# A change to a kernel

A Trainium2 kernel in Tile. Each change is traced through the code before it is run; then its result is given, and at the end why.

## The inputs

From the reference program:

~~~python
D_MODEL = 1024
BATCH = 1
SEQ = 256
DEPTH = 1
N_META = 16
DN_HEADS = 4
DN_HEAD_DIM = 128
DN_WIDTH = DN_HEADS * DN_HEAD_DIM
DN_CONV = 4
DN_CHUNK = 64
SB_HEADS = 8
SB_HEAD_DIM = 64
SB_WIDTH = SB_HEADS * SB_HEAD_DIM
SB_BLOCK = 128
N_BRANCH = 2
IN_COLS = 4 * DN_WIDTH + 2 * DN_HEADS + 3 * SB_WIDTH + N_BRANCH * D_MODEL
SPLIT_POINTS = [3 * DN_WIDTH, 4 * DN_WIDTH, 4 * DN_WIDTH + DN_HEADS, 4 * DN_WIDTH + 2 * DN_HEADS,
                4 * DN_WIDTH + 2 * DN_HEADS + 3 * SB_WIDTH]
COL_DN_V0 = 2 * DN_WIDTH
COL_SB_V0 = 4 * DN_WIDTH + 2 * DN_HEADS + 2 * SB_WIDTH
N_GROUPS = 4
EXPERTS_PER_GROUP = 8
TOP_K_IN_GROUP = 2
EXPERT_FF = 256
DEEPNORM_ALPHA = (2.0 * DEPTH) ** 0.25
DEEPNORM_BETA = (8.0 * DEPTH) ** -0.25
LN_EPS = 1e-5
RMS_EPS = 1e-6
DEPTH_2 = 2
N_MIXERS = 3
N_HEADS = 8
HEAD_DIM = D_MODEL // N_HEADS
ROT_DIM = HEAD_DIM // 4
ROPE_THETA = 500000.0
MOBA_BLOCK = 256
MOBA_TOPK = 3
Q_CHUNK = 16
POOL_WINDOWS = (2, 4, 8, 16)
CONV_WIDTH = 3
def setup_inputs(seed=0):
    out = dict(first_inputs(seed))
    for name, value in second_inputs(seed + 1).items():
        if name != "x":
            out[name + "_2"] = value
    return out
def setup_inputs(seed=0):
    import zlib
    import numpy as np
    out = dict(_drawn_inputs(seed))
    spreads = {}
    factors = {'b_gate': 8.0,
     'dn_norm_g': 7.009,
     'router_group_b': 8.0,
     'router_expert_b': 8.0,
     'norm_mix_2': 4.647,
     'norm_final_2': 22.976,
     'norm_mlp_2': 7.479,
     'pool_scale_2': 8.0}
    for name, (base, spread) in spreads.items():
        noise = np.random.default_rng([zlib.crc32(name.encode()), seed]).standard_normal(out[name].shape)
        drawn = base * np.exp(spread * noise) if base else spread * noise
        out[name] = __import__('jax').numpy.asarray(drawn.astype(out[name].dtype))
    for name, factor in factors.items():
        out[name] = (out[name] * factor).astype(out[name].dtype)
    return out
~~~

## The kernel

This version passes the check below. Parts that the changes do not touch are left out, as marked.

~~~python
from contextlib import ExitStack
import numpy as np
import concourse.bass as bass
import concourse.tile as tile
from concourse import mybir
from concourse.bass import ds
from concourse._compat import with_exitstack
F32 = mybir.dt.float32
F32R = mybir.dt.float32r
I32 = mybir.dt.int32
AF = mybir.ActivationFunctionType
OP = mybir.AluOpType
AX = mybir.AxisListType
PSUM = bass.MemoryType.PSUM
D = 1024
SEQ = 256
META = 16
T = META + SEQ
H = 4
# ... lines 20 to 30 stand in the diff
WINDOWS = (2, 4, 8, 16)
def _consts():
    p = np.arange(128)
    i = p[None, :]
    j = p[:, None]
    parts = {}
    parts["ident"] = np.eye(128)
    parts["ones"] = np.ones((128, 128))
    parts["strict"] = np.where(i > j, 1.0, 0.0)
    tri = np.where(i <= j, 0.0, NEG)
    parts["causal"] = np.concatenate([tri, np.zeros((128, 128)), tri], axis=1)
    parts["iota"] = np.broadcast_to(np.arange(32.0) - 1000.0, (128, 32))
    parts["iota8"] = np.broadcast_to(np.arange(8.0), (128, 8))
    parts["rev4"] = np.broadcast_to(4.0 - np.arange(4.0), (128, 4))
    parts["eid"] = np.broadcast_to(np.concatenate([np.arange(32) // 4, np.arange(32) % 4]).astype(float), (128, 64))
    fr = np.float32(500000.0) ** (-np.arange(0, 32, 2, dtype=np.float32) / np.float32(32.0))
    parts["freq"] = np.broadcast_to(fr[None].astype(np.float32), (128, 16))
    parts["nincl"] = np.where(i >= j, 0.0, NEG)
    for s in (1, 2, 4, 8, 16, 32, 64):
        same = (i // (2 * s)) == (j // (2 * s))
# ... lines 51 to 69 left out
    parts["hmask"] = (np.arange(4)[None, :] == j // 32).astype(float)
    off, o = {}, 0
    for n, a in parts.items():
        off[n] = (o, a.shape[1])
        o += a.shape[1]
    arr = np.concatenate([np.asarray(a, np.float32) for a in parts.values()], axis=1)
    return np.ascontiguousarray(arr), off
_CARR, _COFF = _consts()
_NPERM = _COFF["nincl"][0]
def _pool_matrix():
    t = np.arange(SEQ)
    m = np.zeros((128, 4, 272), np.float32)
    for g, w in enumerate(WINDOWS):
        cnt = np.minimum(t + 1, w).astype(np.float32)
        inside = (t[:, None] <= t[None, :]) & (t[:, None] > t[None, :] - w)
        f = np.where(inside, np.float32(1.0) / cnt[None, :], 0.0) - np.eye(SEQ)
# ... lines 86 to 98 left out
_VCOLS = {}
# ... lines 100 to 116 left out
def host_arrays(inp):
# ... lines 118 to 123 left out
    dnh = np.zeros((128, 2), np.float32)
# ... lines 125 to 135 left out
    a["pos"] = np.ascontiguousarray(f["positions_2"].reshape(2, 128).T)
# ... lines 137 to 158 left out
    ab = np.zeros((1024, 36), np.float32)
# ... lines 160 to 167 left out
    wexp = np.empty((8, 12, 128, 4, 512), np.float32)
    wexp[:, :8, :, :, :256] = gt.transpose(0, 2, 3, 1, 4)
    wexp[:, :8, :, :, 256:] = up.transpose(0, 2, 3, 1, 4)
    dn = f["expert_w_down"][0].reshape(8, 4, 2, 128, 2, 512)
    wexp[:, 8:] = dn.transpose(0, 4, 2, 3, 1, 5).reshape(8, 4, 128, 4, 512)
    a["wexp"] = wexp
# ... lines 174 to 179 left out
        return np.concatenate(o, axis=0)
    pw = f["pool_w_2"][0].reshape(4, 2, 128, 2, 128).transpose(2, 0, 3, 1, 4).reshape(1, 128, 2048)
    qkv = xst(f["attn_w_qkv_2"][0]).reshape(6, 2, 128, 2048)[[0, 2, 1, 3, 4, 5]].reshape(12, 128, 2048)
    a["poolm"] = _pool_matrix()
    post = [qkv, pair(wst(f["attn_w_o_2"][0]), 2), mlp(f["mlp_w_up_2"][0], f["mlp_w_down_2"][0]),
            pw, mlp(f["mlp_w_up_2"][1], f["mlp_w_down_2"][1])]
    a["wpost"] = np.ascontiguousarray(np.concatenate(post, axis=0))
    return a
@with_exitstack
def tile_hybrid_block(ctx: ExitStack, tc: tile.TileContext, A, out, dump=None, stop=99):
    nc = tc.nc
    V, S, G, PE = nc.vector, nc.scalar, nc.gpsimd, nc.tensor
    dump = dump or (lambda *a: None)
    perm = ctx.enter_context(tc.tile_pool(name="perm", bufs=1))
# ... lines 194 to 199 stand in the diff
    wsm = perm.tile([128, 576], F32, name="wsm")
    def C(n, p=slice(0, 128)):
        o, w = _COFF[n]
        return cst[p, o:o + w] if o < _NPERM else cpre[p, o - _NPERM:o - _NPERM + w]
    def col(n, i):
        o, _ = _VCOLS[n]
        return colv[:, o + i:o + i + 1]
    def row(n, pool, tag="row"):
        o, w = _ROWS[n]
        t = pool.tile([128, w], F32, tag=tag, name="row_" + n)
        src = A["rowv"]
        nc.sync.dma_start(t, bass.AP(tensor=src.tensor, offset=src.offset + o, ap=[[0, 128], [1, w]]))
        return t
# ... lines 213 to 216 left out
    def split_into(hi, lo, src, sub=None):
        S.copy(hi, src)
        (sub or V).tensor_tensor(lo, src, hi.bitcast(F32), op=OP.subtract)
    class Stream:
        def __init__(self, dram, n_chunks):
            self.dram, self.i, self.n, self.raw, self.q, self.got = dram, 0, n_chunks, [], [], 0
        def load(self, n):
            while self.got < min(n, self.n):
                self.raw.append(load_chunk(self.dram, self.got))
                self.got += 1
        def split(self):
            i, q = divmod(self.i, 2)
            self.i += 1
            if q == 0:
# ... lines 231 to 237 stand in the diff
        def ahead(self):
            while self.i < 2 * self.n and len(self.q) < 2:
                self.split()
        def half(self):
            self.ahead()
            return self.q.pop(0)
    def ws_half(stream, m0, nk, xh, xl, width, fn, newbank):
        wh, wl = stream.half()
        for q in range(8 // nk):
            p = newbank()
            for k in range(nk):
                o = (q * nk + k) * 128
                PE.matmul(p[:, :width], wh[:, o:o + 128], xh[:, k, :], start=k == 0, stop=False)
# ... lines 251 to 265 left out
    def rsqrt(x, shape):
# ... lines 267 to 270 left out
        ti = small.tile([128, n], I32, tag=f"rs_i{n}", name="rs_i")[:P]
        V.tensor_scalar(ti, x.bitcast(I32), 1, None, op0=OP.arith_shift_right)
        V.tensor_scalar(y.bitcast(I32), ti, -1.0, float(0x5F1FFFF9), op0=OP.mult, op1=OP.add)
        V.tensor_tensor(t, y, y, op=OP.mult)
        V.tensor_tensor(t, t, x, op=OP.mult)
        V.scalar_tensor_tensor(z, t, -RS_A, y, op0=OP.add, op1=OP.mult)
        V.tensor_tensor(t, z, z, op=OP.mult)
        V.tensor_tensor(t, t, x, op=OP.mult)
        V.tensor_scalar(y, t, RS_Q[0], RS_Q[1], op0=OP.mult, op1=OP.add)
        V.tensor_tensor(y, y, t, op=OP.mult)
        V.scalar_tensor_tensor(y, y, RS_Q[2], z, op0=OP.add, op1=OP.mult)
        return y
    def rsqrt1(x):
        P = x.shape[0]
        ti = small.tile([128, 1], I32, tag="r1_i", name="r1_i", bufs=4)[:P]
        y, z, t = [small.tile([128, 1], F32, tag=f"r1_{k}", name="r1", bufs=4)[:P] for k in "yzt"]
        V.tensor_scalar(ti, x.bitcast(I32), 1, None, op0=OP.arith_shift_right)
        V.tensor_scalar(y.bitcast(I32), ti, -1.0, float(0x5F1FFFF9), op0=OP.mult, op1=OP.add)
        V.scalar_tensor_tensor(t, y, x, y, op0=OP.mult, op1=OP.mult)
        V.scalar_tensor_tensor(z, t, -RS_A, y, op0=OP.add, op1=OP.mult)
        V.scalar_tensor_tensor(t, z, x, z, op0=OP.mult, op1=OP.mult)
        V.tensor_scalar(y, t, RS_Q[0], RS_Q[1], op0=OP.mult, op1=OP.add)
        V.tensor_tensor(y, y, t, op=OP.mult)
        V.scalar_tensor_tensor(y, y, RS_Q[2], z, op0=OP.add, op1=OP.mult)
# ... lines 295 to 307 left out
    px = ctx.enter_context(ExitStack())
    pre = px.enter_context(tc.tile_pool(name="pre", bufs=1))
    ps = ctx.enter_context(tc.tile_pool(name="ps", bufs=8, space=PSUM))
    mixx = px.enter_context(ExitStack())
    mix = mixx.enter_context(tc.tile_pool(name="mix", bufs=1, side="right"))
    def bank(name="bank"):
        return ps.tile([128, 512], F32, tag="bank", name=name)
    m_sb = pre.tile([16, D], F32, tag="odh", name="m_sb")
    nc.sync.dma_start(m_sb, A["meta"])
    for c in range(2):
        nc.sync.dma_start(h0[:, c, :], A["x"][c * 128:(c + 1) * 128, :])
    nc.sync.dma_start(colv, A["colv"])
    nc.sync.dma_start(cst, A["cst"][:, :_NPERM])
    wpre = Stream(A["wpre"], len(PRE_ORDER) // 2)
    wpre.load(1)
    nc.sync.dma_start(wsm, A["wsm"])
    wpre.load(2)
    cpre = pre.tile([128, _CARR.shape[1] - _NPERM], F32, name="cpre")
    nc.sync.dma_start(cpre, A["cst"][:, _NPERM:])
    wpre.load(3)
    gdn = row("dn_norm_g", pre, "gdn")
    eb = pre.tile([128, 2, D], F32, tag="g1", name="eb")
    for q in range(2):
        src = A["rowv"]
        nc.sync.dma_start(eb[:, q, :], bass.AP(tensor=src.tensor, offset=src.offset + q * D, ap=[[0, 128], [1, D]]))
    ident = C("ident")
    hh = pre.tile([128, 8, T], F32R, tag="hh", name="hh")
    hl = pre.tile([128, 8, T], F32R, tag="hl", name="hl")
    pk = [bank("pk") for _ in range(8)]
    for src, a, n in ((m_sb, 0, 16), (h0[:, 0, :], 16, 128), (h0[:, 1, :], 144, 128)):
        mu, r = ln_stats(src)
        V.tensor_scalar(src, src, mu, r, op0=OP.subtract, op1=OP.mult)
        for k in range(8):
            PE.transpose(pk[k][:, a:a + n], src[:, k * 128:(k + 1) * 128], ident[:n, :n])
# ... lines 342 to 351 left out
    for c in range(2):
        for q in range(2):
            G.tensor_tensor(h0[:, c, :], h0[:, c, :], eb[:, q, :], op=OP.add if q else OP.mult)
# ... lines 355 to 360 left out
    cv = lambda m: (cq, kT, cvv)[m // 4][:, m % 4, :]
    def dn_evac(m, p):
# ... lines 363 to 367 left out
        S.activation(cv(m), ac, AF.Tanh)
        V.scalar_tensor_tensor(cv(m), cv(m), 1.0, ac, op0=OP.add, op1=OP.mult)
# ... lines 370 to 392 left out
    def invert(At, n, levels, nm):
# ... lines 394 to 397 left out
        bc = lambda m: C(m)[:, None, :].to_broadcast([128, n, 128])
        t0 = mix.tile([128, W], F32, tag=f"inv_t{n}", name="inv_t", bufs=2)
        G.tensor_tensor(w3(t0), w3(At), bc("lev1"), op=OP.mult)
# ... lines 401 to 406 left out
        for s in levels:
            last = s == levels[-1]
            Bt = mix.tile([128, W], F32, tag=f"inv_t{n}", name="inv_b", bufs=2)
            G.tensor_tensor(w3(Bt), w3(At), bc(f"lev{s}"), op=OP.mult)
# ... lines 411 to 427 left out
    def delta():
# ... lines 429 to 450 left out
        for i, (a, b) in enumerate(CH):
            p = bank()
            prow.append(p)
            for h in range(4):
                PE.transpose(p[:b - a, HS[h]], kT[:, h, a:b], ident)
            for h in range(4):
                S.activation(junk(b - a), p[:b - a, HS[h]], AF.Square, accum_out=ssk[:b - a, i * 4 + h:i * 4 + h + 1])
# ... lines 458 to 460 left out
        for i, (a, b) in enumerate(CH):
# ... lines 462 to 480 left out
        G.memset(zz, 0.0)
        for q in (0, 32, 96):
            qs = slice(q, q + 4)
            V.tensor_tensor(zz[qs].rearrange("p (h c) -> p h c", c=32)[:, :, :16],
                            C("zmask")[qs].rearrange("p (h c) -> p h c", c=32)[:, :, :16],
                            st[qs, None, 0:16].to_broadcast([4, 4, 16]), op=OP.mult)
        pz = bank()
        PE.matmul(pz[:, 0:128], C("sel3")[:, 1:2].to_broadcast([128, 128]), zz, start=True, stop=True)
        PE.matmul(pz[:, 128:131], zz, C("sel3"), start=True, stop=True)
# ... lines 490 to 492 left out
        V.scalar_tensor_tensor(dm, pz[:, 0:128], mcol[:, 1:2], C("nincl_m"), op0=OP.subtract, op1=OP.add)
        S.activation(dm, dm, AF.Exp)
        V.tensor_tensor(dm, dm, C("strict_m"), op=OP.mult)
        yield
        mk = mix.tile([128, 128], F32, name="mk")
        G.memset(mk, 0.0)
        G.tensor_copy(mk.rearrange("p (h c) -> p h c", c=32)[:, :, :16], kT[:, :, :16])
        edl = mix.tile([128, 2, 4], F32, name="edl")
        di = {}
        for c in range(2):
# ... lines 503 to 509 left out
            for h in range(4):
                V.scalar_tensor_tensor(di[c][:, HS[h]], pd[:, HS[h]], pc[c][:, 32 + h:33 + h], C("nincl"),
# ... lines 512 to 520 left out
        for c in range(2):
            a = META + c * 128
            ds_ = mix.tile([128, 512], F32, tag="inv_u4", name="dstr", bufs=2)
            G.tensor_tensor(v3(ds_), v3(di[c]), C("strict")[:, None, :].to_broadcast([128, 4, 128]), op=OP.mult)
# ... lines 525 to 531 left out
            gens.append(invert(At, 4, (2, 4, 8, 16, 32, 64), f"{c}"))
# ... lines 533 to 542 left out
        for h in range(4):
            sq = mix.tile([128, T], F32, tag="cacc", name="sq", bufs=3)
            S.activation(sq, cq[:, h, :], AF.Square)
            for c in range(2):
                PE.matmul(pn[:, c * 4 + h:c * 4 + h + 1], sq[:, META + c * 128:META + c * 128 + 128],
                          C("ones")[:, 0:1], start=True, stop=True)
        V.tensor_scalar(rq, pn[:, :8], 1e-6, None, op0=OP.add)
        rq = rsqrt(rq, (128, 8))
        V.tensor_scalar(rq, rq, float(128.0 ** -0.5), None, op0=OP.mult)
        yield
        mv_ = mix.tile([128, 128], F32, name="mvt")
        G.memset(mv_, 0.0)
        G.tensor_copy(mv_.rearrange("p (h c) -> p h c", c=32)[:, :, :16], cvv[:, :, :16])
# ... lines 556 to 568 left out
        live = [0, 1, 2]
        while live:
# ... lines 571 to 581 left out
        V.tensor_tensor(v3(vb), vd[:, None, :].to_broadcast([128, 4, 128]),
                        C("hmask")[:, :, None].to_broadcast([128, 4, 128]), op=OP.mult)
# ... lines 584 to 590 left out
        for c in range(2):
# ... lines 592 to 627 left out
            for h in range(4):
                S.activation(junk(128), oraw[:, c, HS[h]], AF.Square, accum_out=ss[:, h:h + 1])
# ... lines 630 to 638 left out
        ofin.append(oraw)
    ofin = []
    def stick(j, sb):
        vrow = mix.tile([128, 3, 128], F32, tag="sbv", name="sbv", bufs=2)
        p = bank()
        for i, (a, b) in enumerate(CH):
# ... lines 645 to 654 left out
        for h in range(2):
            V.scalar_tensor_tensor(zs[:, h, :], zz_[h][:, :416], 0.125, C("sbmask"), op0=OP.mult, op1=OP.add)
        S.activation(e, zs, AF.Abs)
        S.activation(e, e, AF.Exp, scale=-1.0)
        S.activation(e, e, AF.Ln, bias=1.0)
        yield
        V.scalar_tensor_tensor(e, zs, 0.0, e, op0=OP.max, op1=OP.add)
# ... lines 662 to 665 left out
        G.tensor_tensor(zs, zs, e, op=OP.subtract)
# ... lines 667 to 672 left out
        for h in range(2):
            pt = bank()
            for i, a in enumerate((16, 160, 288)):
                PE.transpose(pt[:, HS[i]], zs[:, h, a:a + 128], ident)
            for i, a in enumerate((0, 144)):
# ... lines 678 to 690 left out
    def fill():
        sb = None
        pz2 = [None, None]
        for kind, m in FILL:
            if kind == "sb":
# ... lines 696 to 698 left out
                if m % 3 == 2:
                    sticks.append(stick(m // 3, sb))
            elif kind == "z":
# ... lines 702 to 704 left out
                if m == 3:
                    for c in range(2):
# ... lines 707 to 709 left out
                        G.tensor_tensor(v3(zr[:, c, :]), v3(zr[:, c, :]), gdn[:, None, :].to_broadcast([128, 4, 128]),
# ... lines 711 to 718 left out
    for n, m in enumerate(DN_ORDER):
# ... lines 720 to 722 left out
        if n in DN_STEPS:
            next(M)
    m_on = f_on = True
    while m_on or f_on or sticks:
# ... lines 727 to 730 left out
        if sticks and next(sticks[0], "end") == "end":
            sticks.pop(0)
    oraw = ofin[0]
    for c in range(2):
        V.tensor_tensor(oraw[:, c, :], oraw[:, c, :], zr[:, c, :], op=OP.mult)
        p = bank()
        for h in range(4):
            PE.transpose(p[:, HS[h]], oraw[:, c, HS[h]], ident)
        split_into(odh[:, :, c * 128:(c + 1) * 128], odl[:, :, c * 128:(c + 1) * 128], v3(p))
    mixx.close()
    rowp = ctx.enter_context(tc.tile_pool(name="rowp", bufs=2, side="right", reuse_waits="tile"))
    r2x = ctx.enter_context(ExitStack())
    ring2 = r2x.enter_context(tc.tile_pool(name="ring2", bufs=N_RING2, side="right", reuse_waits="tile"))
    exq = []
# ... lines 745 to 760 stand in the diff
    def sb_evac(m, p):
        V.scalar_tensor_tensor(gT(8 + m), gT(8 + m), 1.0, p[:, :SEQ], op0=OP.add, op1=OP.mult)
    def dn_merge(m, p):
        V.scalar_tensor_tensor(gT(m), gT(m), 1.0, p[:, :SEQ], op0=OP.add, op1=OP.mult)
        G.tensor_tensor(gT(m), gT(m), gT(8 + m), op=OP.add)
        S.activation(mh[:, m, :], gT(m), AF.Copy, scale=0.5)
        V.scalar_tensor_tensor(ml[:, m, :], gT(m), 0.5, mh[:, m, :].bitcast(F32), op0=OP.mult, op1=OP.subtract)
    wpre.ahead()
    for i in range(4):
        prefetch(i // 2)
        ws_half(wpre, 2 * i, 4, osh, osl, SEQ, sb_evac, bank)
    for i in range(4):
        prefetch(2 + i // 2)
        ws_half(wpre, 2 * i, 4, odh, odl, SEQ, dn_merge, bank)
    pw = {}
    for n in range(2):
        pw[n] = [bank(), bank()]
        for k0 in range(0, 8, 2):
            prefetch(4 + n * 4 + k0 // 2)
# ... lines 780 to 786 left out
    def accs():
        return [[bank("acc") for _ in range(2)] for _ in range(2)]
    evac_i = [0]
    def evac(dst, src):
        evac_i[0] += 1
        if evac_i[0] % 2:
            S.copy(dst, src)
        else:
            V.tensor_copy(dst, src)
    def transposed(src, newbank=bank2):
        ps4 = [newbank() for _ in range(4)]
        for c in range(2):
            for k in range(8):
                PE.transpose(ps4[k // 2][:, (k % 2) * 256 + c * 128:(k % 2) * 256 + c * 128 + 128],
                             src[:, c, k * 128:(k + 1) * 128], ident)
        return [ps4[k // 2][:, (k % 2) * 256:(k % 2 + 1) * 256] for k in range(8)]
    def normalise(src, before):
        for c in range(2):
            before(c)
            mu, r = ln_stats(src[:, c, :])
            if c == 0:
                V.tensor_scalar(src[:, c, :], src[:, c, :], mu, r, op0=OP.subtract, op1=OP.mult)
            else:
                nm = small.tile([128, 1], F32, tag="nm", name="nm")
                V.scalar_tensor_tensor(nm, mu, -1.0, r, op0=OP.mult, op1=OP.mult)
                S.activation(src[:, c, :], src[:, c, :], AF.Identity, bias=nm, scale=r)
    def affine(i, dst, src, g, b):
        if i % 2:
            V.tensor_scalar(dst, src, g, b, op0=OP.mult, op1=OP.add)
        else:
            S.activation(dst, src, AF.Identity, bias=b, scale=g)
    mx = ctx.enter_context(ExitStack())
    ring3[0] = mx.enter_context(tc.tile_pool(name="ring3", bufs=N_RING3, reuse_waits="tile"))
    moe = mx.enter_context(tc.tile_pool(name="moe", bufs=1, reuse_waits="tile"))
    rb = row("rb", moe, "rb")
# ... lines 822 to 828 left out
    lT = moe.tile([36, SEQ], F32, name="lT")
# ... lines 830 to 833 left out
    L = moe.tile([128, 2, 36], F32, name="L")
    V.tensor_tensor(L, pl2[:, :72].rearrange("p (c n) -> p c n", n=36),
                    rb[:, None, :].to_broadcast([128, 2, 36]), op=OP.add)
    def rt(shape, name, dt=F32, **kw):
        return moe.tile([128] + shape, dt, name=name, **kw)
    def tt(o, a, b, op):
        V.tensor_tensor(o, a, b, op=op)
    gm = rt([2, 1], "gm")
    V.tensor_reduce(gm, L[:, :, 0:4], axis=AX.X, op=OP.max)
    gd = rt([2, 4], "gd")
    tt(gd, L[:, :, 0:4], gm.to_broadcast([128, 2, 4]), OP.subtract)
    goh = rt([2, 4], "goh")
    V.scalar_tensor_tensor(goh, gd, -(2.0 ** -25), C("rev4")[:, None, :].to_broadcast([128, 2, 4]),
                           op0=OP.is_ge, op1=OP.mult)
    gm2 = rt([2, 1], "gm2")
    V.tensor_reduce(gm2, goh, axis=AX.X, op=OP.max)
    tt(goh, goh, gm2.to_broadcast([128, 2, 4]), OP.is_equal)
    g48 = goh[:, :, :, None].to_broadcast([128, 2, 4, 8])
    sl_ = rt([2, 4, 8], "sl")
    tt(sl_, L[:, :, 4:36].rearrange("p c (g e) -> p c g e", e=8), g48, OP.mult)
    sel = rt([2, 8], "sel")
    V.tensor_reduce(sel, sl_.rearrange("p c g e -> p c e g"), axis=AX.X, op=OP.add)
    top = rt([2, 8], "top")
    tix = rt([2, 8], "tix", mybir.dt.uint32)
# ... lines 858 to 861 left out
    tf = rt([2, 2, 1], "tf")
    V.tensor_copy(tf[:, :, :, 0], tix[:, :, 0:2])
    oh = rt([2, 2, 8], "oh")
    for c in range(2):
        tt(oh[:, c], C("iota8")[:, None, :].to_broadcast([128, 2, 8]), tf[:, c].to_broadcast([128, 2, 8]), OP.is_equal)
    m8 = rt([2, 8], "m8")
    tt(m8, oh[:, :, 0, :], oh[:, :, 1, :], OP.add)
    msk = rt([2, 4, 8], "msk")
# ... lines 870 to 872 left out
    PE.matmul(pr[:, 0:64], C("strict"), msk_, start=True, stop=False)
    PE.matmul(pr[:, 32:64], C("ones"), msk_[:, 0:32], start=False, stop=True)
    rk = rt([2, 32], "rk")
    V.scalar_tensor_tensor(rk.rearrange("p c e -> p (c e)"), msk_, -1000.0, pr[:, :64], op0=OP.mult, op1=OP.add)
    def one_hot(g):
        t = moe.tile([128, 2, 128], F32, tag="G", name="G", bufs=2)
        tt(t.rearrange("p c (e j) -> p c e j", j=CAP), C("iota")[:, None, None, :].to_broadcast([128, 2, 4, CAP]),
           rk[:, :, g * 4:(g + 1) * 4, None].to_broadcast([128, 2, 4, CAP]), OP.is_equal)
# ... lines 881 to 883 left out
    PE.matmul(pc_[:, 0:32], C("ones"), msk_[:, 0:32], start=True, stop=False)
    PE.matmul(pc_[:, 0:32], C("ones"), msk_[:, 32:64], start=False, stop=True)
    ge_ = rt([2, 4], "ge")
    S.activation(ge_, gd, AF.Exp)
    gs = rt([2, 1], "gs")
    V.tensor_reduce(gs, ge_, axis=AX.X, op=OP.add)
    w2 = rt([2, 2, 1], "w2")
    tt(w2[:, :, 1, :], top[:, :, 1:2], top[:, :, 0:1], OP.subtract)
    S.activation(w2[:, :, 1, :], w2[:, :, 1, :], AF.Exp)
    wd = rt([2, 1], "wd")
# ... lines 894 to 899 left out
    cmb = rt([2, 4, 8], "cmb")
    tt(cmb, m8[:, :, None, :].to_broadcast([128, 2, 4, 8]), g48, OP.mult)
    cmb_ = cmb.rearrange("p c g e -> p c (g e)")
    cnt = rt([32], "cnt")
    nb = rt([32], "nb")
    ci = rt([32], "ci")
    cx = rt([32], "cx")
    ctr = rt([1], "ctr")
    n_ext = moe.tile([1, 1], I32, name="n_ext")
    def count_blocks():
        V.tensor_copy(cnt, pc_[:, 0:32])
        V.tensor_scalar(nb, cnt, float(CAP), None, op0=OP.is_gt)
        for m_ in range(2, SEQ // CAP):
# ... lines 913 to 951 stand in the diff
        for k0 in range(0, 8, 4):
            p = bank2()
            for k in range(k0, k0 + 4):
                for c in range(2):
                    PE.matmul(p[:, (k - k0) * 128:(k - k0 + 1) * 128], h0[:, c, k * 128:(k + 1) * 128], Gt[:, c, :],
                              start=c == 0, stop=c == 1)
            for k in range(k0, k0 + 4):
                affine(k, xt[:, k, :], p[:, (k - k0) * 128:(k - k0 + 1) * 128], col("ln1g", k), col("ln1b", k))
        return xt
# ... lines 961 to 968 stand in the diff
        off = rt([32], "xoff")
        V.tensor_scalar(off, cx, ctr, float(CAP), op0=OP.subtract, op1=OP.mult)
        V.tensor_scalar(off, off, float(-CAP), None, op0=OP.add)
        jk = rt([32], "xjk")
        who = rt([2], "xwho")
        for q in range(2):
            V.scalar_tensor_tensor(jk, act, 1.0, C("eid")[:, q * 32:(q + 1) * 32], op0=OP.mult, op1=OP.mult,
                                   accum_out=who[:, q:q + 1])
        whoi = moe.tile([1, 2], I32, name="xwhoi")
# ... lines 978 to 992 stand in the diff
            V.scalar_tensor_tensor(jk, act, 1.0, cmb_[:, c, :], op0=OP.mult, op1=OP.mult, accum_out=s1[:, c, 1:2])
            V.tensor_scalar(gx[:, c, :], C("iota"), s1[:, c, 0:1], None, op0=OP.is_equal)
            V.tensor_scalar(gxc[:, c, :], gx[:, c, :], s1[:, c, 1:2], None, op0=OP.mult)
        px_ = bank2()
        for k in range(8):
# ... lines 998 to 1012 stand in the diff
                w = weights(k // 2)
            PE.matmul(pg[:CAP, :], xx[:, k, :], w[:, (k % 2) * 512:(k % 2 + 1) * 512], start=k == 0, stop=k == 7)
        hid = moe.tile([128, 256], F32, tag="hid", name="xhid", bufs=2)[:CAP]
        S.activation(hid, pg[:CAP, :256], AF.Silu)
        V.tensor_tensor(hid, hid, pg[:CAP, 256:], op=OP.mult)
        pt = bank2()
        for q in range(2):
            PE.transpose(pt[:, q * CAP:(q + 1) * CAP], hid[:, q * 128:(q + 1) * 128], ident[:CAP, :CAP])
        hT = rt([2, CAP], "xhT")
        S.copy(hT.rearrange("p q s -> p (q s)"), pt[:, :2 * CAP])
        for n in range(2):
            ys = moe.tile([128, 512], F32, tag="ys", name="xys", bufs=2)[:CAP]
            w = weights(4 + n)
            py = bank2()
            for q in range(2):
                PE.matmul(py[:CAP, :], hT[:, q, :], w[:, q * 512:(q + 1) * 512], start=q == 0, stop=q == 1)
            S.copy(ys, py[:CAP, :])
# ... lines 1030 to 1035 stand in the diff
        for c in range(2):
            for a in pend:
                scatter(*a, c)
        pend.clear()
# ... lines 1040 to 1049 stand in the diff
        tt(gc.rearrange("p c (e j) -> p c e j", j=CAP), Gt.rearrange("p c (e j) -> p c e j", j=CAP),
           cmb.rearrange("p c g e -> p c (g e)")[:, :, g * 4:(g + 1) * 4, None].to_broadcast([128, 2, 4, CAP]), OP.mult)
        if g + 1 < NG:
            Gt = one_hot(g + 1)
        pg = bank2()
        for k in range(8):
            w = exq.pop(0).rearrange("p (e n) -> p e n", n=512)
            for e in range(4):
                PE.matmul(pg[32 * e:32 * e + 32, :], xt[:, k, 32 * e:32 * e + 32], w[:, e, :], start=k == 0, stop=k == 7)
            prefetch(n_slots)
            if k == 2:
                pP = bank2()
                for c in range(2):
                    PE.transpose(pP[:, c * 128:(c + 1) * 128], gc[:, c, :], ident)
                Pm = moe.tile([128, SEQ], F32, tag="Pm", name="Pm", bufs=2)
                evac(Pm, pP[:, :SEQ])
            if k == 4:
                if ya is None:
                    ya = accs()
                flush()
        hid = moe.tile([128, 256], F32, tag="hid", name="hid", bufs=2)
# ... lines 1071 to 1077 left out
        hT = moe.tile([128, 2, 128], F32, tag="hT", name="hT", bufs=2)
        evac(hT, pt[:, :256].rearrange("p (q s) -> p q s", s=128))
        for n in range(2):
            py = bank2()
            for i in range(2):
                w = exq.pop(0).rearrange("p (e n) -> p e n", n=512)
                for e in range(4):
                    PE.matmul(py[32 * e:32 * e + 32, :], hT[:, i, 32 * e:32 * e + 32], w[:, e, :],
                              start=i == 0, stop=i == 1)
                prefetch(n_slots)
            ys = moe.tile([128, 512], F32, tag="ys", name="ys", bufs=2)
            evac(ys, py)
            pend.append((g, n, Pm, ys))
        if g == NG - 2:
            g1 = row("ln1_g", rowp)
            b1 = row("ln1_b", rowp)
            for c in range(2):
                for t, op in ((g1, OP.mult), (b1, OP.add)):
                    G.tensor_tensor(h0[:, c, :], h0[:, c, :], t, op=op)
    flush()
    def added(c):
        for n in range(2):
            sl = (slice(None), c, slice(n * 512, n * 512 + 512))
            V.scalar_tensor_tensor(h0[sl], h0[sl], ALPHA, ya[c][n], op0=OP.mult, op1=OP.add)
    normalise(h0, added)
# ... lines 1103 to 1108 stand in the diff
        V.scalar_tensor_tensor(xl[:, k, :], x[:, k, :], col(gname, k), xh[:, k, :].bitcast(F32),
                               op0=OP.mult, op1=OP.subtract)
    def parts():
        return (post.tile([128, 8, SEQ], F32R, tag="xh", name="xh"), post.tile([128, 8, SEQ], F32R, tag="xl", name="xl"))
    x = post.tile([128, 8, SEQ], F32, name="x")
    xh, xl = parts()
    pk = transposed(h0)
    for k in range(8):
        affine(k, x[:, k, :], pk[k], col("ln2g", k), col("ln2b", k))
        scaled(x, k, "nmix0", xh, xl)
# ... lines 1119 to 1137 stand in the diff
    atx = ctx.enter_context(ExitStack())
    at = atx.enter_context(tc.tile_pool(name="at", bufs=1, reuse_waits="tile"))
    qkT = [at.tile([128, 8, SEQ], F32, name=n) for n in ("qT", "kTT")]
    vv = at.tile([128, 2, D], F32, name="vv")
    oh_ = at.tile([128, 8, SEQ], F32R, name="oh")
    ol_ = at.tile([128, 8, SEQ], F32R, name="ol")
    SC = float(1.0 / np.sqrt(128.0))
    rs = [None, None]
    def rope_rows(n, pb):
        out_ = []
        for c in range(2):
            r = at.tile([128, 4, 128], F32, tag="qrow", name="qrow", bufs=4)
            S.activation(r.rearrange("p h d -> p (h d)"), pb[c], AF.Copy, scale=rs[c])
            sn = trig[:, 0, c, None, :].to_broadcast([128, 4, 16])
            cs = trig[:, 1, c, None, :].to_broadcast([128, 4, 16])
            t4 = at.tile([128, 4, 4, 16], F32, tag="rot", name="rot", bufs=2)
            x1, x2 = r[:, :, 0:16], r[:, :, 16:32]
            for i_, (u_, v_) in enumerate(((x1, cs), (x2, sn), (x2, cs), (x1, sn))):
# ... lines 1156 to 1158 left out
            out_.append(r)
# ... lines 1160 to 1168 left out
    def scores(h):
# ... lines 1170 to 1173 left out
        V.tensor_tensor(sc, p[:, :384], C("causal"), op=OP.add)
# ... lines 1175 to 1181 left out
        V.tensor_scalar(sc[:, 0:128], sc[:, 0:128], mx_[:, 2:3], None, op0=OP.mult)
        V.tensor_scalar(sc[:, 128:384], sc[:, 128:384], mx_[:, 3:4], None, op0=OP.mult)
        scs[h] = sc
    pts = {}
    def probs(h):
        p = bank4()
        for i_ in range(3):
            PE.transpose(p[:, HS[i_]], scs[h][:, HS[i_]], ident)
        pts[h] = at.tile([128, 384], F32, tag="pT", name="pT", bufs=3)
        evac(pts[h], p[:, :384])
    def values(h):
        hs_ = slice(h * 128, h * 128 + 128)
        po = bank4()
# ... lines 1195 to 1202 stand in the diff
        pb = [bank2(), bank2()]
        for k0 in range(0, 8, 2):
            xs_half(wpost, k0, 8, xh, xl, pb)
            if n == 0 and k0 == 4:
                rs[:] = rstd_columns(acc, bank4)
            if k0 == 2:
                for f in later:
                    f()
                later = []
            if n == 4 and k0 >= 4:
                scores(k0 // 2 - 2)
            if n == 5:
                scores(2 + k0 // 2)
                probs(k0 // 2)
        if n < 4:
            later.append(rope_rows(n, pb))
        else:
            for c in range(2):
                S.activation(vv[:, c, (n - 4) * 512:(n - 3) * 512], pb[c], AF.Copy, scale=rs[c])
    scores(6)
    values(0)
    scores(7)
    values(1)
    for h in range(4, 8):
        probs(h)
        values(h - 2)
    values(6)
    values(7)
    def residual(gname, xh, xl, acc):
# ... lines 1232 to 1241 stand in the diff
    atx.close()
    dump("x1", x)
    if stop <= 3:
        return
    def mlp(xh, xl, acc, after):
        ac = [bank4("acc") for _ in range(4)]
        hb, r2 = {}, []
        def up(g):
            hh_ = post.tile([128, 4, SEQ], F32R, tag="mh", name="mhh", bufs=2)
            hl_ = post.tile([128, 4, SEQ], F32R, tag="ml", name="mhl", bufs=2)
            hb[g] = (hh_, hl_)
            def fn(m, p):
                t = post.tile([128, SEQ], F32, tag="relu", name="relu", bufs=3)
                S.activation(t, p[:, :SEQ], AF.Relu)
                V.tensor_tensor(t, t, t, op=OP.mult)
                split_into(hh_[:, m, :], hl_[:, m, :], t)
            for m in range(4):
                ws_half(wpost, m, 8, xh, xl, SEQ, fn, bank2)
        def tile_of(m, g, k, wh, wl, first, last):
            hh_, hl_ = hb[g]
            ms = slice(m * 128, m * 128 + 128)
            o = ac[m // 2][:, (m % 2) * 256:(m % 2 + 1) * 256]
            PE.matmul(o, wh[:, ms], hh_[:, k, :], start=first, stop=False)
            PE.matmul(o, wl[:, ms], hh_[:, k, :], start=False, stop=False)
# ... lines 1266 to 1272 stand in the diff
            r2.append(t)
        up(0)
        for g in range(8):
            if g < 7:
                up(g + 1)
            if g == 0:
                scale()
            if g < 7:
                for k in range(4):
                    wh, wl = wpost.half()
                    for m in range(8):
                        tile_of(m, g, k, wh, wl, g == 0 and k == 0 and m % 2 == 0, False)
                continue
            for k in range(0, 4, 2):
                ws = [wpost.half(), wpost.half()]
                for m in range(8):
                    for j in range(2):
                        tile_of(m, g, k + j, *ws[j], False, k + j == 3 and m % 2 == 1)
                    if k == 2 and m % 2:
                        t = post.tile([128, 2, SEQ], F32, tag="scaled", name="scaled", bufs=2)
# ... lines 1293 to 1301 stand in the diff
        return
    plx = ctx.enter_context(ExitStack())
    pl_ = plx.enter_context(tc.tile_pool(name="pool", bufs=1, reuse_waits="tile"))
    pmat = pl_.tile([128, 4, 272], F32, name="pmat")
    nc.sync.dma_start(pmat.rearrange("p g t -> p (g t)"), A["poolm"])
    ph = pl_.tile([128, 8, SEQ], F32R, name="ph")
    plo = pl_.tile([128, 8, SEQ], F32R, name="plo")
    rows = pl_.tile([128, 2, D], F32, name="rows")
    pr4 = []
    for kq in range(2):
        for c in range(2):
            p = bank2()
            for k in range(4):
                PE.transpose(p[:, HS[k]], x[:, kq * 4 + k, c * 128:(c + 1) * 128], ident)
            pr4.append((kq, c, p))
    rs = rstd_columns(acc2, bank4)
# ... lines 1318 to 1321 left out
            V.tensor_scalar(rows[:, c, kq * 512:(kq + 1) * 512], p, rs[c], None, op0=OP.mult)
    for g in range(4):
        p = bank2()
        for k in range(2):
            ks = slice((2 * g + k) * 128, (2 * g + k + 1) * 128)
            o = p[:, k * 256:(k + 1) * 256]
            PE.matmul(o[:, 128:256], rows[:, 1, ks], pmat[:, g, 144:272], start=True, stop=False)
            PE.matmul(o[:, 128:144], rows[:, 0, ks], pmat[:, g, 128:144], start=False, stop=True)
            PE.matmul(o[:, 0:128], rows[:, 0, ks], pmat[:, g, 0:128], start=True, stop=True)
        for k in range(2):
            kk = 2 * g + k
            pk_ = p[:, k * 256:(k + 1) * 256]
            S.activation(ph[:, kk, :], pk_, AF.Copy, scale=col("nmix1", kk))
# ... lines 1335 to 1341 stand in the diff
            m = 4 * q + j
            p = bank4()
            for k in range(2):
                ws_ = slice((j * 2 + k) * 128, (j * 2 + k + 1) * 128)
                kk = m // 2 * 2 + k
                PE.matmul(p[:, :SEQ], wh[:, ws_], ph[:, kk, :], start=k == 0, stop=False)
                PE.matmul(p[:, :SEQ], wl[:, ws_], ph[:, kk, :], start=False, stop=False)
# ... lines 1349 to 1359 stand in the diff
        if m % 4 == 3:
            for c in range(2):
                p = bank2()
                for k in range(4):
                    PE.transpose(p[:, HS[k]], x[:, m - 3 + k, c * 128:(c + 1) * 128], ident)
                pend[c].append(p)
    mlp(xh, xl, acc, last)
    dump("x4", x)
    rs = rstd_columns(acc2, bank4)
    for c in range(2):
        o = post.tile([128, D], F32, tag="ofin", name="ofin", bufs=2)
        for n in range(2):
            ns = slice(n * 512, n * 512 + 512)
# ... lines 1373 to 1388 left out
~~~

## The check

Each version is built for the chip and then run in the instruction-level simulator with its race detector on. The run must end, and the outputs must be finite and agree with the reference within bounds. A version can fail by a data race, a semaphore race, a deadlock, NaN or inf, wrong values, a read of memory that it has not written, or a refusal by the build. The simulator fills memory that was never written with NaN and refuses most reads of bytes that still belong to an earlier tile. Tile gives a tile its slot at its first write; tiles of one tag take their slots in the order in which the code first writes them, while other ready work may be reordered; a deadlock over slots is found when the kernel is built. The race detector takes semaphore waits and drains, with what follows from them, as order. Queue order serves between TensorE's matmuls and transposes, except in the row-tile case below; on another engine it does not order a compute instruction's write after an earlier compute instruction's read, whatever the distance. It also counts as data races, when nothing orders them, two engines on one PSUM bank and 32-partition quadrant, reads included; two matmuls from different row tiles of one tiling mode into one bank and quadrant; and two Pool instructions in which different Q7 cores both read or both write the same 16 partitions, the cores being counted from each operand's start partition. A wait on an engine's compute instruction covers its earlier compute instructions. Most reads of SBUF or PSUM bytes last written under another tensor's name are refused, padding included.

## Change 1, to the kernel above

~~~diff
--- before.py
+++ after.py
@@ -20,11 +20,12 @@
 SBH = 8
 NG = 8
 CAP = 32
-LOOP_AT = 3
+SPARE_AT = 2
+LOOP_AT = 5
 N_RING = 3
 N_RING2 = 10
 N_RING3 = 4
-DN_STEPS = (2, 4, 5, 6, 7, 8, 9, 10)
+DN_STEPS = (2, 4, 7, 8, 9, 10, 11)
 ALPHA = float(np.float32(2.0 ** 0.25))
 NEG = -1e30
 BIG = 1e30
@@ -194,6 +195,7 @@
     small = ctx.enter_context(tc.tile_pool(name="small", bufs=2))
     ring = ctx.enter_context(tc.tile_pool(name="ring", bufs=N_RING))
     cvt = ctx.enter_context(tc.tile_pool(name="cvt", bufs=2))
+    cvp = [cvt]
     act1 = ctx.enter_context(tc.tile_pool(name="act1", bufs=1))
     cst = perm.tile([128, _NPERM], F32, name="cst")
     colv = perm.tile([128, _NV], F32, name="colv")
@@ -231,7 +233,7 @@
                 self.load(i + N_RING)
                 self.cur = self.raw.pop(0)
             s = slice(q * 1024, q * 1024 + 1024)
-            w = cvt.tile([128, 2048], F32R, tag="cv", name="wsplit")
+            w = cvp[self.i // 2 % len(cvp)].tile([128, 2048], F32R, tag="cv", name="wsplit")
             wh, wl = w[:, :1024], w[:, 1024:]
             split_into(wh, wl, self.cur[:, s])
             self.q.append((wh, wl))
@@ -745,16 +747,20 @@
     exn = [0]
     n_slots = N_RING2 + N_RING + 2 + N_RING3
     def prefetch(n):
-        while len(exq) < n and exn[0] < 96:
+        while len(exq) < n and exn[0] < 99:
             i = exn[0]
             exn[0] += 1
             j = i % n_slots
             pool, tag = ((ring2, "w") if j < N_RING2 else (ring, "w") if j < N_RING2 + N_RING else
                          (cvt, "cv") if j < N_RING2 + N_RING + 2 else (ring3[0], "w"))
             t = pool.tile([128, 2048], F32, tag=tag, name="wexp")
-            last_load[0] = nc.sync.dma_start(t, A["wexp"][i // 12, i % 12].rearrange("p e n -> p (e n)"))
+            if 0 <= i - 12 * SPARE_AT < 3:
+                last_load[0] = spare_load[0](t, i - 12 * SPARE_AT)
+            else:
+                g, k = divmod(i if i < 12 * SPARE_AT else i - 3, 12)
+                last_load[0] = nc.sync.dma_start(t, A["wexp"][g, k].rearrange("p e n -> p (e n)"))
             exq.append(t)
-    last_load = [None]
+    last_load, spare_load = [None], [None]
     ring3 = [None]
     mh = pre.tile([128, 8, SEQ], F32R, tag="hh", name="mh")
     ml = pre.tile([128, 8, SEQ], F32R, tag="hl", name="ml")
@@ -913,39 +919,8 @@
             V.scalar_tensor_tensor(nb, cnt, float(CAP * m_), nb, op0=OP.is_gt, op1=OP.add)
         V.tensor_tensor_scan(ci, nb, nb, 0.0, op0=OP.add, op1=OP.bypass)
         tt(cx, ci, nb, OP.subtract)
-        V.tensor_copy(n_ext, ci[0:1, 31:32])
+        V.tensor_scalar(n_ext, ci[0:1, 31:32], -1.0, 0.0, op0=OP.add, op1=OP.max)
         V.memset(ctr, 0.0)
-    pos_i = perm.tile([128, 2], I32, name="pos_i")
-    nc.sync.dma_start(pos_i, A["pos"])
-    pos = perm.tile([128, 2], F32, name="pos")
-    V.tensor_copy(pos, pos_i)
-    ang = perm.tile([128, 2, 2, 16], F32, name="ang")
-    for c in range(2):
-        V.tensor_scalar(ang[:, 0, c, :], C("freq"), pos[:, c:c + 1], None, op0=OP.mult)
-    TWO_PI = 2.0 * np.pi
-    parts_, rest = [], TWO_PI
-    for bits in (8, 8, 8):
-        e_ = np.floor(np.log2(rest))
-        q_ = np.floor(rest / 2.0 ** (e_ - bits + 1)) * 2.0 ** (e_ - bits + 1)
-        parts_.append(float(q_))
-        rest -= q_
-    parts_.append(float(np.float32(rest)))
-    a0 = ang[:, 0].rearrange("p c f -> p (c f)")
-    a1 = ang[:, 1].rearrange("p c f -> p (c f)")
-    ki = perm.tile([128, 32], I32, name="ki")
-    kf = perm.tile([128, 32], F32, name="kf")
-    V.tensor_scalar(ki, a0, float(1.0 / TWO_PI), None, op0=OP.mult)
-    V.tensor_copy(kf, ki)
-    for q_ in parts_:
-        V.scalar_tensor_tensor(a0, kf, -q_, a0, op0=OP.mult, op1=OP.add)
-    PI = float(np.nextafter(np.float32(np.pi), np.float32(0)))
-    V.tensor_scalar(a1, a0, float(np.pi / 2), None, op0=OP.add)
-    V.tensor_scalar(kf, a1, PI, -TWO_PI, op0=OP.is_gt, op1=OP.mult)
-    V.tensor_tensor(a1, a1, kf, op=OP.add)
-    angf = ang.rearrange("p a c f -> p (a c f)")
-    V.tensor_scalar(angf, angf, PI, -PI, op0=OP.min, op1=OP.max)
-    trig = perm.tile([128, 2, 2, 16], F32, name="trig")
-    S.activation(trig.rearrange("p a c f -> p (a c f)"), angf, AF.Sin)
     prefetch(n_slots)
     def gather(g, Gt):
         xt = moe.tile([128, 8, 128], F32, tag="xt", name="xt", bufs=2)
@@ -961,8 +936,39 @@
     xt = gather(0, G0)
     count_blocks()
     ya = None
+    pos_i = moe.tile([128, 2], I32, name="pos_i")
+    nc.sync.dma_start(pos_i, A["pos"])
+    pos = moe.tile([128, 2], F32, name="pos")
+    V.tensor_copy(pos, pos_i)
+    ang = moe.tile([128, 2, 2, 16], F32, name="ang")
+    for c in range(2):
+        V.tensor_scalar(ang[:, 0, c, :], C("freq"), pos[:, c:c + 1], None, op0=OP.mult)
+    TWO_PI = 2.0 * np.pi
+    parts_, rest = [], TWO_PI
+    for bits in (8, 8, 8):
+        e_ = np.floor(np.log2(rest))
+        q_ = np.floor(rest / 2.0 ** (e_ - bits + 1)) * 2.0 ** (e_ - bits + 1)
+        parts_.append(float(q_))
+        rest -= q_
+    parts_.append(float(np.float32(rest)))
+    a0 = ang[:, 0].rearrange("p c f -> p (c f)")
+    a1 = ang[:, 1].rearrange("p c f -> p (c f)")
+    ki = moe.tile([128, 32], I32, name="ki")
+    kf = moe.tile([128, 32], F32, name="kf")
+    V.tensor_scalar(ki, a0, float(1.0 / TWO_PI), None, op0=OP.mult)
+    V.tensor_copy(kf, ki)
+    for q_ in parts_:
+        V.scalar_tensor_tensor(a0, kf, -q_, a0, op0=OP.mult, op1=OP.add)
+    PI = float(np.nextafter(np.float32(np.pi), np.float32(0)))
+    V.tensor_scalar(a1, a0, float(np.pi / 2), None, op0=OP.add)
+    V.tensor_scalar(kf, a1, PI, -TWO_PI, op0=OP.is_gt, op1=OP.mult)
+    V.tensor_tensor(a1, a1, kf, op=OP.add)
+    angf = ang.rearrange("p a c f -> p (a c f)")
+    V.tensor_scalar(angf, angf, PI, -PI, op0=OP.min, op1=OP.max)
+    trig = perm.tile([128, 2, 2, 16], F32, name="trig")
+    S.activation(trig.rearrange("p a c f -> p (a c f)"), angf, AF.Sin)
     lg, lb = _VCOLS["ln1g"][0], _VCOLS["ln1b"][0]
-    def overflow():
+    def who_is_next():
         act = rt([32], "xact")
         V.tensor_scalar(act, cx, ctr, None, op0=OP.is_le)
         V.scalar_tensor_tensor(act, ci, ctr, act, op0=OP.is_gt, op1=OP.mult)
@@ -978,15 +984,16 @@
         V.tensor_copy(whoi, who[0:1, :])
         eg = nc.values_load(whoi[0:1, 0:1], engines=[mybir.EngineType.SP], min_val=0, max_val=7)
         ej = nc.values_load(whoi[0:1, 1:2], engines=[mybir.EngineType.SP], min_val=0, max_val=3)
-        def weights(i):
-            t = rowp.tile([128, 1024], F32, tag="row", name="wx")
-            src = A["wexp"][ds(eg, 1), 2 * i:2 * i + 2, :, ds(ej, 1), :]
-            nc.sync.dma_start(t.rearrange("p (k n) -> p k n", n=512), src.rearrange("a k p b n -> p (a k) (b n)"))
-            return t
+        return act, off, eg, ej
+    def spare_weights(t, eg, ej, i, n):
+        src = A["wexp"][ds(eg, 1), i:i + n, :, ds(ej, 1), :]
+        return nc.sync.dma_start(t.rearrange("p (k n) -> p k n", n=512), src.rearrange("a k p b n -> p (a k) (b n)"))
+    def spare_tokens(act, off):
         gx = rt([2, CAP], "xG")
         gxc = rt([2, CAP], "xGc")
         sv = rt([2, 32], "xsv")
         s1 = rt([2, 2], "xs1")
+        jk = rt([32], "xjk2")
         for c in range(2):
             tt(sv[:, c, :], rk[:, c, :], off, OP.add)
             V.scalar_tensor_tensor(jk, act, 1.0, sv[:, c, :], op0=OP.mult, op1=OP.mult, accum_out=s1[:, c, 0:1])
@@ -998,15 +1005,17 @@
             for c in range(2):
                 PE.matmul(px_[:, k * CAP:(k + 1) * CAP], h0[:, c, k * 128:(k + 1) * 128], gx[:, c, :],
                           start=c == 0, stop=c == 1)
-        xx = moe.tile([128, 8, CAP], F32, tag="hT", name="xx", bufs=2)
+        xx = rt([8, CAP], "xx")
         V.tensor_tensor(xx, px_[:, :8 * CAP].rearrange("p (k s) -> p k s", s=CAP),
                         colv[:, lg:lg + 8, None].to_broadcast([128, 8, CAP]), op=OP.mult)
         V.tensor_tensor(xx, xx, colv[:, lb:lb + 8, None].to_broadcast([128, 8, CAP]), op=OP.add)
         pp = bank2()
         for c in range(2):
             PE.transpose(pp[:CAP, c * 128:(c + 1) * 128], gxc[:, c, :], ident)
-        pm = moe.tile([128, SEQ], F32, tag="Pm", name="xpm", bufs=2)[:CAP]
+        pm = moe.tile([CAP, SEQ], F32, name="xpm")
         V.tensor_copy(pm, pp[:CAP, :SEQ])
+        return xx, pm
+    def spare_block(xx, pm, weights):
         pg = bank2()
         for k in range(8):
             if k % 2 == 0:
@@ -1030,6 +1039,16 @@
             for c in range(2):
                 PE.matmul(ya[c][n], pm[:, c * 128:(c + 1) * 128], ys, start=False, stop=False)
         V.tensor_scalar(ctr, ctr, 1.0, None, op0=OP.add)
+    def overflow():
+        act, off, eg, ej = who_is_next()
+        xx, pm = spare_tokens(act, off)
+        def weights(i):
+            t = rowp.tile([128, 1024], F32, tag="row", name="wx")
+            spare_weights(t, eg, ej, 2 * i, 2)
+            return t
+        spare_block(xx, pm, weights)
+    act, off, eg, ej = who_is_next()
+    spare_load[0] = lambda t, j: spare_weights(t, eg, ej, 4 * j, 4)
     def scatter(g, n, Pm, ys, c):
         PE.matmul(ya[c][n], Pm[:, c * 128:(c + 1) * 128], ys, start=g == 0, stop=g == NG - 1)
     def flush():
@@ -1040,10 +1059,17 @@
     pend = []
     Gt = G0
     for g in range(NG):
+        if g == SPARE_AT - 1:
+            spare = spare_tokens(act, off)
+        if g == SPARE_AT:
+            flush()
+            wsp = [exq.pop(0) for _ in range(3)]
+            spare_block(*spare, lambda i: wsp[i // 2][:, (i % 2) * 1024:(i % 2 + 1) * 1024])
+            prefetch(n_slots)
         if g == LOOP_AT:
             flush()
             with tc.issue_after(last_load[0].ins):
-                n_x = nc.values_load(n_ext[0:1, 0:1], min_val=0, max_val=15)
+                n_x = nc.values_load(n_ext[0:1, 0:1], min_val=0, max_val=14)
             with tc.For_i(0, n_x, 1):
                 overflow()
         gc = moe.tile([128, 2, 128], F32, tag="gc", name="gc")
@@ -1103,6 +1129,7 @@
     mx.close()
     r2x.close()
     post = ctx.enter_context(tc.tile_pool(name="post", bufs=1, reuse_waits="tile"))
+    cvp.append(ctx.enter_context(tc.tile_pool(name="cvt2", bufs=2, reuse_waits="tile")))
     wpost = Stream(A["wpost"], 81)
     def scaled(x, k, gname, xh, xl):
         S.activation(xh[:, k, :], x[:, k, :], AF.Copy, scale=col(gname, k))
@@ -1119,19 +1146,24 @@
     dump("h2", x)
     if stop <= 2:
         return
-    def mean_square(x, k, acc):
-        sq = post.tile([128, SEQ], F32, tag="sq", name="sq", bufs=2)
-        S.activation(sq, x[:, k, :], AF.Square)
-        if k == 0:
-            G.tensor_copy(acc, sq)
+    def mean_square(x, m, acc):
+        sq = post.tile([128, 2, SEQ], F32, tag="sq", name="sq", bufs=2)
+        S.activation(sq, x[:, m - 1:m + 1, :], AF.Square)
+        if not acc:
+            acc.append(sq)
+        elif m < 7:
+            t = post.tile([128, 2, SEQ], F32, tag="acc", name="acc", bufs=2)
+            G.tensor_tensor(t, acc[0], sq, op=OP.add)
+            acc[0] = t
         else:
-            G.tensor_tensor(acc, acc, sq, op=OP.add)
-    def sum_tile():
-        return post.tile([128, SEQ], F32, tag="acc", name="acc", bufs=2)
+            acc.append(sq)
     def rstd_columns(acc, newbank):
         p = newbank()
         for c in range(2):
-            PE.matmul(p[:, c:c + 1], acc[:, c * 128:(c + 1) * 128], C("ones")[:, 0:1], start=True, stop=True)
+            for i, a in enumerate(acc):
+                for j in range(2):
+                    PE.matmul(p[:, c:c + 1], a[:, j, c * 128:(c + 1) * 128], C("ones")[:, 0:1],
+                              start=i == j == 0, stop=i == j == 1)
         t = small.tile([128, 2], F32, tag="ms", name="ms")
         V.tensor_scalar(t, p[:, :2], 1.0 / D, 1e-6, op0=OP.mult, op1=OP.add)
         return [rsqrt1(t[:, c:c + 1]) for c in range(2)]
@@ -1195,8 +1227,8 @@
         PE.matmul(po[:, 0:256], vv[:, 0, hs_], pts[h][:, 0:256], start=True, stop=False)
         PE.matmul(po[:, 128:256], vv[:, 1, hs_], pts[h][:, 256:384], start=False, stop=True)
         split_into(oh_[:, h, :], ol_[:, h, :], po[:, :256])
-    acc = sum_tile()
-    for k in range(8):
+    acc = []
+    for k in range(1, 8, 2):
         mean_square(x, k, acc)
     later = []
     for n in range(6):
@@ -1232,10 +1264,11 @@
         def fn(m, p):
             V.tensor_tensor(x[:, m, :], x[:, m, :], p[:, :SEQ], op=OP.add)
             scaled(x, m, gname, xh, xl)
-            mean_square(x, m, acc)
+            if m % 2:
+                mean_square(x, m, acc)
         return fn
     xh, xl = parts()
-    acc = sum_tile()
+    acc = []
     fn = residual("nmlp0", xh, xl, acc)
     for i in range(8):
         ws_half(wpost, i, 8, oh_, ol_, SEQ, fn, bank2)
@@ -1266,7 +1299,9 @@
             PE.matmul(o, wh[:, ms], hl_[:, k, :], start=False, stop=last)
         def scale():
             p = bank2()
-            PE.matmul(p[:, :SEQ], C("ones"), acc, start=True, stop=True)
+            for i, a in enumerate(acc):
+                for j in range(2):
+                    PE.matmul(p[:, :SEQ], C("ones"), a[:, j, :], start=i == j == 0, stop=i == j == 1)
             t = post.tile([128, SEQ], F32, tag="r2", name="r2")
             V.tensor_scalar(t, p[:, :SEQ], 1.0 / D, 1e-6, op0=OP.mult, op1=OP.add)
             V.reciprocal(t, t)
@@ -1293,9 +1328,8 @@
                         V.tensor_tensor(t, ac[m // 2].rearrange("p (a t) -> p a t", a=2),
                                         r2[0][:, None, :].to_broadcast([128, 2, SEQ]), op=OP.mult)
                         V.tensor_tensor(x[:, m - 1:m + 1, :], x[:, m - 1:m + 1, :], t, op=OP.add)
-                        after(m - 1)
                         after(m)
-    acc2 = sum_tile()
+    acc2 = []
     mlp(xh, xl, acc, lambda m: mean_square(x, m, acc2))
     dump("x2", x)
     if stop <= 4:
@@ -1335,7 +1369,7 @@
             V.scalar_tensor_tensor(plo[:, kk, :], pk_, col("nmix1", kk), ph[:, kk, :].bitcast(F32),
                                    op0=OP.mult, op1=OP.subtract)
     xh, xl = parts()
-    acc = sum_tile()
+    acc = []
     for q in range(2):
         wh, wl = wpost.half()
         for j in range(4):
@@ -1349,11 +1383,12 @@
                 PE.matmul(p[:, :SEQ], wh[:, ws_], plo[:, kk, :], start=False, stop=k == 1)
             V.scalar_tensor_tensor(x[:, m, :], p[:, :SEQ], col("pscale", m), x[:, m, :], op0=OP.mult, op1=OP.add)
             scaled(x, m, "nmlp1", xh, xl)
-            mean_square(x, m, acc)
+            if m % 2:
+                mean_square(x, m, acc)
     plx.close()
     dump("x3", x)
     nf = row("norm_final", rowp)
-    acc2 = sum_tile()
+    acc2 = []
     pend = [[], []]
     def last(m):
         mean_square(x, m, acc2)
~~~

### Trace

1. Hunks in order.
- Constants: `SPARE_AT = 2`, `LOOP_AT` 3 to 5, seven `DN_STEPS`.
- `cvp = [cvt]`; `split` picks its pool from `cvp`, tag "cv".
- `prefetch` counts to 99, and indices 24..26 go through `spare_load`.
- `n_ext` becomes max(ci-1, 0) in int32.
- The rotary setup moves later; its scratch goes from `perm` to `moe`, while `trig` stays in `perm`.
- `overflow` is cut into `who_is_next`, `spare_weights`, `spare_tokens` and `spare_block`. `xx`, `xpm` and `xjk2` get tags of their own.
- The expert loop gains the spare token step at g=1 and the spare block at g=2. The dynamic loop moves to g=5, max 14.
- `cvt2` is opened after `post`.
- `mean_square` works on pairs of k with a list accumulator. `rstd_columns`, `scale` and the callers follow it.

2. `DN_STEPS`. Old steps of `M` were emitted at n = 2,4,5,6,7,8,9,10; new ones at 2,4,7,8,9,10,11. Could a step read `kT`, `cq` or `cvv` before its evacuation is emitted? The first seven steps come at the same n or later, and the eighth falls into the `while m_on` loop. None moves ahead of a producer. What `fill` shares with that eighth step lies in left-out lines; the printed ones show no held tile in conflict.

3. `split`. `self.i += 1` stands before the pool index, so the index uses 1,2,3,4,5,6: //2 gives 0,1,1,2,2,3, and mod 2 gives 0,1,1,0,0,1. Could this overfill a pool? Each half is its own tile in a two-slot pool. Any four consecutive halves take two from each pool (0110, 1100, 1001, 0011). The widest use, `ws = [wpost.half(), wpost.half()]`, holds two popped halves and at most one queued when the second is popped: three live. A pool never needs a third. For `wpre`, `len(cvp)` is 1 and the index is always 0. Both `wh` and `wl` are fully written before use.

4. `prefetch`. `n_slots` = 10+3+2+4 = 19. Is `spare_load[0]` still None when i=24 comes up? Before the loop nothing has been popped, so `exn` is at most 19. The lambda is assigned before `for g`. At g=0 the fifth pop brings i=23, the sixth brings i=24. After i=26, `i - 3` gives 24, so divmod is (2,0); i=98 gives 95, (7,11). Groups 0 and 1 pop 24 tiles, then `wsp` pops 24, 25, 26, and group 2 begins at 27. The order agrees.

5. Slot turns. i=24 has j=5, in `ring2`. After `wsp` is popped, `exn` is 24+19=43, and 43%19=5 is again `ring2`, wanting the slot that `wsp[0]` frees. `prefetch(n_slots)` stands after `spare_block`, so the readers precede the new writers in the code. No circular slot wait.

6. Weight layout. `spare_weights(t, eg, ej, 4 * j, 4)` loads chunks 0-3, 4-7, 8-11 as [128,4,512] = 2048 columns. `wsp[i // 2]` with halves of 1024: i=0 gives chunks 0,1; i=1 gives 2,3; i=3 gives 6,7; i=4 gives 8,9; i=5 gives 10,11. The old form used `2 * i:2 * i + 2`, the same chunks. The down part is stored as n*2+i, so chunks 8,9 are n=0. Correct.

7. Who writes `act`, `off`, `whoi`? `count_blocks()` writes `cnt`, `nb`, `ci`, `cx` and `ctr`, and stands before the outer `who_is_next()`. `whoi` is int32 and is read by SP only after that write; the DMAs the SP queue already has are i<19, `pos` and earlier loads, none of which needs `whoi`. So SP cannot block its own producer.

8. No overflow at all: `act` is all zero, eg=ej=0, `s1`=0. `iota` runs -1000..-969, so `gx` and `gxc` are zero. `xx` is then the finite ln1b, and `pm` is zero, adding zero to `ya`. `ctr` becomes 1 and `n_ext` = max(-1,0)=0. With total 3: the spare takes ctr=0, the loop makes 2 trips with ctr 1 and 2. The total is bounded: 512 assignments, nb = ceil(c/32)-1, at most 7 each for two full experts, 14. Less one is 13, within `max_val=14`.

9. PSUM of `ya`. Allocated at g=0,k=4. Group 0's scatters with start=True are flushed at g=1,k=4. At g=2 `flush()` emits group 1's scatters, then `spare_block` adds with start=False. Is any bit cleared later? Only g==0 starts, so no. The K=32 matmul begins at partition 0, and each bank receives no other row tile of that mode.

10. Shared tags. At g=2 `ys` (2 slots) is free of group 1 because `flush` cleared `pend` first; `xys` takes the slots, its scatter matmuls follow at once, and group 2 takes them afterwards. `xx` and `xpm` must live from g=1 to g=2. Their old tags "hT" and "Pm" would be turned by group 1, but the new tags are private. `xpm` is [32,256], written in full by `V.tensor_copy(pm, pp[:CAP, :SEQ])`, with one PSUM input. `xact` is rewritten at g=5, after its last read at g=1.

11. `h0`. The spare reads it at g=1, the loop at g=5; the affine write by `G` is at g == NG-2 = 6. The later `LOOP_AT` still precedes it. `rowp` tiles of the loop end before ln1_g is loaded.

12. `mean_square`. m=1: acc=[sq1]. m=3: t1=sq1+sq3, list [t1]. m=5: t2=t1+sq5. m=7: append, [t2, sq7]. All eight k are present, two per tile. `start=i == j == 0` holds only at (0,0), `stop=i == j == 1` only at (1,1). In `rstd_columns`, column 0's group has ended before column 1's start clears the bank's bits, and by the Trainium skill's PSUM page the clear leaves data alone. Values are right.

13. Liveness of "sq" and "acc", 2 slots each: sq5 follows t1's read of sq1, sq7 follows t2's read of... more exactly it needs sq3's slot, free after t1. The next chain needs `sq7` and `t2` released: `rstd_columns` at n==0 precedes `residual`; `scale` at g==0 precedes the mlp end; the second `rstd_columns` precedes the pool stage's chain. No deadlock.

14. Callers. Only odd m reach `mean_square`; in `residual` and the pool stage x[:, m-1] and x[:, m] are both updated by then. In `mlp`, the pair is added before `after(m)`. `last` still sees m=3 and m=7 for its transposes.

15. Rotary move. `C("freq")` lies in `cst`, below `_NPERM`. `ang` slot 1 is written through `a1` before `angf` reads it; `trig` is written before `mx.close()`, and lives in `perm`.

16. Space. `cvt2` adds 16 KiB and `post` about 4 KiB, after `ring3`, `moe` and the 80 KiB `ring2` are closed. The attention phase is well filled: the visible `at` and `post` tiles come to over 110 KiB beside ring, `cvt`, `rowp` and `perm`. Several widths are in left-out lines, so the total cannot be formed. This is the chief open risk.

17. Weighing. No certain fault was met. The riskiest new access is the register-addressed load into ring slots ahead of group 2, closed by `spare_load[0]` being set before the first pop and by `wsp = [exq.pop(0) for _ in range(3)]` matching indices 24..26. Remaining doubt: a space refusal. The forecast is a pass.

Verdict before the run: it passes the check (chance of passing: 79 in 100).

### Result

The version passed the check.

## Why change 1 passed

A near version deadlocked:

~~~text
DeadlockException: Deadlock detected!
Tile xys_3560 (needed by I-3564, InstTensorCopy from kernel.py::1038) is waiting for a slot of tag 'ys' of pool 'moe' (bufs=2); all of that tag's slots are held by ys_3526, ys_3541.
Tile gc_3835 (needed by I-3836, InstTensorTensor from kernel.py::846) is waiting for a slot of tag 'gc' (without tag= or offset=, a tile's tag is its name) of pool 'moe' (bufs=1); all of that tag's slots are held by gc_3708.
Tile G_4110 (needed by I-4111, InstTensorTensor from kernel.py::846) is waiting for a slot of tag 'G' (without tag= or offset=, a tile's tag is its name) of pool 'moe' (bufs=2); all of that tag's slots are held by G_3710, G_3837.
[cut]
~~~

From that version to this one:

~~~diff
--- before.py
+++ after.py
@@ -1063,4 +1063,5 @@
             spare = spare_tokens(act, off)
         if g == SPARE_AT:
+            flush()
             wsp = [exq.pop(0) for _ in range(3)]
             spare_block(*spare, lambda i: wsp[i // 2][:, (i % 2) * 1024:(i % 2 + 1) * 1024])
~~~

The rule comes from the checker and the message: a tile takes its slot at its first write, and an expert's tag "ys" has two slots. At g = 2, `pend` still holds group 1's two `ys` tiles, one for each n. The spare block's `ys` tiles (name "xys") use the same tag, `tag="ys", name="xys", bufs=2`. The `flush()` at `if g == SPARE_AT:` issues group 1's scatters first, so both slots are released before `S.copy(ys, py[:CAP, :])` needs one.

The near version lacks only that `flush()`. Its message says that xys_3560 waits while ys_3526 and ys_3541 hold all slots. Their last readers, the scatters, then stand at g = 2, k = 4, behind the spare block. Likely the cycle closes on `ya[c][n]`: the spare's matmuls and the later scatters write the same accumulators in code order, and the spare's need xys first. The waits for `gc` and `G` look like followers: group 3 and later tiles queue behind the stalled work.

The loop at g = 5 has its own `flush()` before `overflow()`. That near deadlock is found while building, so nothing reaches a chip.

The trace in hindsight. Step 10 decided it: "`ys` (2 slots) is free of group 1 because `flush` cleared `pend` first" is exactly the line the near version lacks. Step 17 named the register-addressed load as riskiest instead.

Step 8 is false in "at most 7 each for two full experts, 14" and "Less one is 13". Three experts with 225, 225 and 62 tokens give 7 + 7 + 1 = 15 blocks from 512 assignments. Less one is 14, exactly `max_val=14`.

Steps 2 and 16 rested partly on left-out lines. The result settles both, the space doubt included.

To carry over. When a block is moved between a loop's deferred readers and their flush, count the slots of every tag it shares with the deferred tiles, and where these hold all of that tag's slots, check that their readers are issued before the block's first write to that tag.
